# A change to a kernel

A Trainium2 kernel in raw Bass. Each change is traced through the code before it is run; then its result is given, and at the end why.

## The inputs

From the reference program:

~~~python
D_MODEL = 1024
BATCH = 1
SEQ = 2048
DEPTH = 1
POOL_WIDTH = D_MODEL
POOL_GROUPS = 4
POOL_GROUP_WIDTH = POOL_WIDTH // POOL_GROUPS
POOL_WINDOWS = (2, 4, 8, 16)
GLA_HEADS = 4
GLA_KEY_WIDTH = D_MODEL // 2
GLA_VALUE_WIDTH = D_MODEL
GLA_HEAD_K = GLA_KEY_WIDTH // GLA_HEADS
GLA_HEAD_V = GLA_VALUE_WIDTH // GLA_HEADS
GLA_GATE_RANK = 16
GLA_GATE_NORMALIZER = 16.0
GLA_CHUNK = 64
N_BRANCHES = 2
RMS_EPS = 1e-6
IN_SPLITS = (POOL_WIDTH, POOL_WIDTH, GLA_KEY_WIDTH, GLA_KEY_WIDTH, GLA_VALUE_WIDTH, GLA_VALUE_WIDTH, GLA_GATE_RANK, GLA_GATE_RANK, D_MODEL, D_MODEL)
IN_WIDTH = sum(IN_SPLITS)
kernel_name = "hybrid_pool_gla_gated_block"
_drawn_inputs = setup_inputs
def setup_inputs(seed: int = 0) -> dict:
    key = jax.random.key(seed)
    ks = jax.random.split(key, 20)
    def nrm(k, shape, scale):
        return jax.random.normal(k, shape, jnp.float32) * scale
    L = DEPTH
    return {
        "x": nrm(ks[0], (BATCH, SEQ, D_MODEL), 1.0),
        "c": nrm(ks[1], (BATCH, D_MODEL), 1.0),
        "w_ada": nrm(ks[2], (L, D_MODEL, 3 * D_MODEL), 0.5 * D_MODEL ** -0.5),
        "b_ada": nrm(ks[3], (L, 3 * D_MODEL), 0.02),
        "g_pre": 1.0 + nrm(ks[4], (L, D_MODEL), 0.02),
        "g_post": 1.0 + nrm(ks[5], (L, D_MODEL), 0.02),
        "w_in": nrm(ks[6], (L, D_MODEL, IN_WIDTH), D_MODEL ** -0.5),
        "pool_w": nrm(ks[7], (L, POOL_GROUPS, POOL_GROUP_WIDTH, POOL_GROUP_WIDTH), POOL_GROUP_WIDTH ** -0.5),
        "pool_scale": 1.0 + nrm(ks[8], (L, POOL_WIDTH), 0.02),
        "gk_up_fwd": nrm(ks[9], (L, GLA_GATE_RANK, GLA_KEY_WIDTH), GLA_GATE_RANK ** -0.5),
        "gk_bias_fwd": nrm(ks[10], (L, GLA_KEY_WIDTH), 0.02),
        "gk_up_bwd": nrm(ks[11], (L, GLA_GATE_RANK, GLA_KEY_WIDTH), GLA_GATE_RANK ** -0.5),
        "gk_bias_bwd": nrm(ks[12], (L, GLA_KEY_WIDTH), 0.02),
        "gla_norm_g": 1.0 + nrm(ks[13], (L, GLA_HEAD_V), 0.02),
        "w_proj_pool": nrm(ks[14], (L, POOL_WIDTH, D_MODEL), POOL_WIDTH ** -0.5),
        "w_proj_gla": nrm(ks[15], (L, GLA_VALUE_WIDTH, D_MODEL), GLA_VALUE_WIDTH ** -0.5),
        "w_out": nrm(ks[16], (L, D_MODEL, D_MODEL), D_MODEL ** -0.5),
    }
def setup_inputs(seed=0):
    import zlib
    import numpy as np
    out = dict(_drawn_inputs(seed))
    spreads = {}
    factors = {'g_pre': 5.643,
     'g_post': 22.443,
     'pool_scale': 26.478,
     'gk_bias_fwd': 64.0,
     'gk_bias_bwd': 64.0,
     'gla_norm_g': 64.0}
    for name, (base, spread) in spreads.items():
        noise = np.random.default_rng([zlib.crc32(name.encode()), seed]).standard_normal(out[name].shape)
        drawn = base * np.exp(spread * noise) if base else spread * noise
        out[name] = jnp.asarray(drawn.astype(out[name].dtype))
    for name, factor in factors.items():
        out[name] = (out[name] * factor).astype(out[name].dtype)
    return out
~~~

## The kernel

This version passes the check below. Parts that the changes do not touch are left out, as marked.

~~~python
import numpy as np
import concourse.bass as bass
from concourse import mybir
F32 = mybir.dt.float32
F32R = mybir.dt.float32r
BF16 = mybir.dt.bfloat16
I32 = mybir.dt.int32
ALU = mybir.AluOpType
ACT = mybir.ActivationFunctionType
ds = bass.ds
P = 128
T = 2048
D = 1024
KT = D // P
NB = T // 512
HEADS = 4
# ... lines 17 to 19 left out
UPH = T // UNIT
UNITS = HEADS * UPH
# ... lines 22 to 24 left out
GROUPS = 4
WINDOWS = (2, 4, 8, 16)
PAD = max(WINDOWS) // 2
# ... lines 28 to 30 left out
M_PIN, M_PGATE, M_BGP, M_BGG, M_Q, M_K, M_LR = 0, 8, 16, 24, 32, 36, 40
M_ALL = 41
V_C, V_BADA, V_GPRE, V_PSCALE, V_GKB, V_GNORM, V_GPOST = 0, 8, 32, 40, 48, 56, 58
V_ROWS = 66
START = 2
ENGINES = 5
def build(nc, x, c, w_ada, b_ada, g_pre, g_post, w_in, pool_w, pool_scale, gk_up_fwd, gk_bias_fwd,
# ... lines 38 to 50 left out
    def sem(name):
        return nc.alloc_semaphore(name)
    proj = nc.dram_tensor("proj", (M_ALL, P, T), F32).ap()
    decayed = nc.dram_tensor("decayed", (UNITS, P, 4, UNIT), F32).ap()
    v_ch = nc.dram_tensor("v_ch", (HEADS * NB, 2, P, 512), F32).ap()
    gate_ch = nc.dram_tensor("gate_ch", (HEADS * NB, 2, P, 512), F32).ap()
# ... lines 57 to 59 left out
    merged = nc.dram_tensor("merged", (KT, P, T), F32).ap()
# ... lines 61 to 74 left out
    weights_at = keep.at
# ... lines 76 to 80 left out
    h_hi = big("h_hi", [P, KT, T], F32R)
    h_lo = big("h_lo", [P, KT, T], F32R)
    above = big.at
# ... lines 84 to 93 left out
    tile_out = r1("tile_out", [P, 2, T])
# ... lines 95 to 138 left out
    gate_row = Region(limit // 64 * 64 - 4 * D)("gate_row", [P, D])
    r4 = Region(above)
# ... lines 141 to 145 left out
    rw = Region(weights_at)
    pw_in = rw("pw_in", [P, GROUPS, 2, 256])
    pw_hi = rw("pw_hi", [P, GROUPS, 2, 256], F32R)
    pw_lo = rw("pw_lo", [P, GROUPS, 2, 256], F32R)
    assert r4.at <= limit // 64 * 64 - 4 * D
    r5 = Region(above)
    src_in = r5("src_in", [P, 2, T])
    y_out = r5("y_out", [P, 2, T])
    sig_at_sbuf = r5.at
    sig_in = r5("sig_in", [P, 2, T])
    r7 = Region(low)
    wo_hi = r7("wo_hi", [P, KT, D], F32R)
    wo_lo = r7("wo_lo", [P, KT, D], F32R)
    m_in = [r7(f"m_in{s}", [P, KT, P]) for s in range(2)]
    m_hi = [r7(f"m_hi{s}", [P, KT, P], F32R) for s in range(2)]
    m_lo = [r7(f"m_lo{s}", [P, KT, P], F32R) for s in range(2)]
    x_in = [r7(f"x_in{s}", [P, D]) for s in range(2)]
    fin = [r7(f"fin{s}", [P, D]) for s in range(2)]
# ... lines 164 to 171 stand in the diff
    swept, credits_given = sem("swept"), sem("credits_given")
    early = []
    def sem01(name):
        early.append(nc.alloc_semaphore(name))
        return early[-1]
    unused = iter(early)
    def again(name):
        return next(unused)
    consts_ready = sem01("consts_ready")
    rows_loaded = sem01("rows_loaded")
    rows_cleared = sem01("rows_cleared")
    vecs_turned, vecs_ready, c_ready = sem01("vecs_turned"), sem01("vecs_ready"), sem01("c_ready")
    ada_loaded = [sem01(f"ada_loaded{s}") for s in range(4)]
    ada_used, ada_step, mod_part, mod_ready = sem01("ada_used"), sem01("ada_step"), sem01("mod_part"), sem01("mod_ready")
    x_loaded = [sem01(f"x_loaded{s}") for s in range(3)]
    sumsq_ready, var_ready, std_ready, rstd_ready = sem01("sumsq_ready"), sem01("var_ready"), sem01("std_ready"), sem01("rstd_ready")
    xn_ready, x_turned, x_used = sem01("xn_ready"), sem01("x_turned"), sem01("x_used")
    hi_ready, full_ready, lo_ready = sem01("hi_ready"), sem01("full_ready"), sem01("lo_ready")
    lo_ready_dve = sem01("lo_ready_dve")
    w_loaded = [sem01(f"w_loaded{s}") for s in range(2)]
    w_hi_ready = sem01("w_hi_ready")
    w_ready = sem01("w_ready")
    product_done = sem01("product_done")
    ps_free = [sem01(f"ps_free{s}") for s in range(2)]
    tile_ready, tile_scaled = sem01("tile_ready"), sem01("tile_scaled")
    tile_stored = [sem(f"tile_stored{s}") for s in range(2)]
    tile_free = [sem01(f"tile_free{s}") for s in range(2)]
    decay_free = sem01("decay_free")
    lr_loaded, gk_loaded, q_loaded, k_loaded = sem01("lr_loaded"), sem01("gk_loaded"), sem01("q_loaded"), sem01("k_loaded")
    gk_cleared = sem01("gk_cleared")
    abs_done, expneg_done, logsig_ready = sem01("abs_done"), sem01("expneg_done"), sem01("logsig_ready")
# ... lines 203 to 215 stand in the diff
        eng.drain().then_inc(swept, 1)
        eng.wait_ge(swept, ENGINES - 1)
    def wait_apart(eng, *waits):
        for s, v in waits:
            eng.wait_ge(s, v)
        eng.sem_inc(passed, 1)
    def split_product(pe, banks, lhs_hi, lhs_lo, rhs_hi, rhs_lo, k, first_k, last_k):
        for b in range(NB):
            pe.matmul(banks[:, b], lhs_hi, rhs_hi[:, k, ds(512 * b, 512)], start=first_k, stop=False)
        for b in range(NB):
            pe.matmul(banks[:, b], lhs_hi, rhs_lo[:, k, ds(512 * b, 512)], start=False, stop=False)
        for b in range(NB):
            last = pe.matmul(banks[:, b], lhs_lo, rhs_hi[:, k, ds(512 * b, 512)], start=False, stop=last_k)
        return last
    kb_loaded = [sem01(f"kb_loaded{s}") for s in range(2)]
    gate_loaded = [sem01(f"gate_loaded{s}") for s in range(2)]
    gate_product, gate_sum, gate_wide_ready, gate_spread = (sem01(n) for n in (
        "gate_product", "gate_sum", "gate_wide_ready", "gate_spread"))
# ... lines 234 to 240 stand in the diff
    dec_loaded = [sem(f"dec_loaded{s}") for s in range(2)]
    gla_gate_loaded = [sem(f"gla_gate_loaded{s}") for s in range(2)]
    scores_done, attn_done = sem("scores_done"), sem("attn_done")
    states_product = sem("states_product")
    kf_copied, score_copied, score_ready = sem("kf_copied"), sem("score_copied"), sem("score_ready")
    sf_ready, zf_ready = sem("sf_ready"), sem("zf_ready")
    ss_ready, sd_ready, rs_ready, normed, o_turned, og_ready = (sem(n) for n in (
        "ss_ready", "sd_ready", "rs_ready", "normed", "o_turned", "og_ready"))
    og_stored = [sem(f"og_stored{s}") for s in range(2)]
    pooled_loaded = [again(f"pooled_loaded{s}") for s in range(2)]
    pg_loaded = [again(f"pg_loaded{s}") for s in range(2)]
# ... lines 252 to 257 stand in the diff
    pj_hi_ready, pj_ready, pj_product = again("pj_hi_ready"), again("pj_ready"), again("pj_product")
    sig_loaded = [again(f"sig_loaded{e}") for e in range(2)]
    y_loaded = [again(f"y_loaded{e}") for e in range(2)]
    gated, summed = again("gated"), again("summed")
# ... lines 262 to 269 stand in the diff
    m_hi_ready, m_ready, out_product = again("m_hi_ready"), again("m_ready"), again("out_product")
    ss7_ready, var7_ready, sd7_ready, rs7_ready, normed7, fin_ready = (again(n) for n in (
        "ss7_ready", "var7_ready", "sd7_ready", "rs7_ready", "normed7", "fin_ready"))
    out_stored = [sem(f"out_stored{s}") for s in range(2)]
    QK_USES = 1 + 2 * HEADS
    CLASSES = ("p_in", "p_gate", "decay_fwd", "v", "gla_gate", "decay_bwd", "bg_pool", "bg_gla")
    TILES = [n for n in CLASSES if not n.startswith("decay")]
    COLUMN = {"p_in": C_PIN, "p_gate": C_PGATE, "v": C_V, "gla_gate": C_GGATE, "bg_pool": C_BGP, "bg_gla": C_BGG}
    TILE_AT = {"p_in": M_PIN, "p_gate": M_PGATE, "bg_pool": M_BGP, "bg_gla": M_BGG}
    FUNC = {"p_in": ACT.Copy, "p_gate": ACT.Silu, "v": ACT.Copy, "gla_gate": ACT.Silu,
            "bg_pool": ACT.Sigmoid, "bg_gla": ACT.Sigmoid}
    USES, WTILES = len(CLASSES), len(TILES)
    IN_SLOT = [(QK_USES + 1) // 2, QK_USES // 2]
    w_in_v = w_in[0].rearrange("(k p) n -> p k n", p=P)
    def slot(p):
        return (QK_USES + p) % 2
    def in_slot(p, j, each):
        return IN_SLOT[slot(p)] + (each // 2) * j + sum(slot(q) == slot(p) for q in range(p))
    def use_of(t):
        return CLASSES.index(TILES[t])
    def banks(s):
# ... lines 291 to 296 stand in the diff
        def _(sp):
            sp.wait_ge(rows_cleared, 1)
            for at, n, src in ((V_C, 8, c), (V_BADA, 24, b_ada), (V_GPRE, 8, g_pre), (V_PSCALE, 8, pool_scale),
# ... lines 300 to 312 left out
            barrier(sp, 1)
            with sp.Fori(0, HEADS) as h:
# ... lines 315 to 318 left out
            def load_tile(t, j):
                sp.wait_ge(w_ready, START + QK_USES + WTILES * j + t - 1)
                sp.dma_start(stage[:, slot(t)], w_in_v[:, :, ds(COLUMN[TILES[t]] + P * j, P)]).then_inc(w_loaded[slot(t)], 16)
            with sp.Fori(0, HEADS) as h:
                with sp.Fori(0, 2) as s:
# ... lines 324 to 334 left out
                    sp.dma_start(q_half[:, :], proj[M_Q + h, :, ds(HALF * s, HALF)]).then_inc(q_loaded, 16)
                    sp.dma_start(k_half[:, :], proj[M_K + h, :, ds(HALF * s, HALF)]).then_inc(k_loaded, 16)
                    for t in range(2, WTILES):
                        load_tile(t, j)
            barrier(sp, 2)
            def load_group(b, g, back):
                if back is not None:
                    wait_apart(sp, (kv_turned, back))
                n = 2 * HEADS * 2 - 1 - g - 2 * b
# ... lines 344 to 347 left out
            for m in range(2):
                sp.dma_start(gate_w[:, m], ada_v[:, :, 2 * D + P * m:2 * D + P * m + P]).then_inc(gate_loaded[m], 16)
            with sp.Fori(0, UNITS // 8 - 1) as b:
# ... lines 351 to 354 left out
            def load_gates(n, g):
                sp.dma_start(gate_u[g][:, :, :], gate_ch[n].rearrange("a p t -> p a t")).then_inc(gla_gate_loaded[g], 16)
# ... lines 357 to 362 stand in the diff
            for m in range(2, KT):
# ... lines 364 to 369 stand in the diff
                    wait_apart(sp, (attn_done, START + 4 * n + 4))
                    load_decayed(n + 2, g)
                    store_units(n, g)
# ... lines 373 to 380 stand in the diff
                sp.dma_start(stage[:, e], wt_v[:, :, ds(P * m, P)]).then_inc(pj_loaded[e], 16)
            def load_pooled(b, g):
                s = g % 2
                sp.wait_ge(pooled_ready, START + GROUPS * b + g - 1)
                sp.dma_start(pooled_in[s][:, :, :], pooled_ch[2 * g:2 * g + 2, :, ds(512 * b, 512)]
                             .rearrange("a p t -> p a t")).then_inc(pooled_loaded[s], 16)
                sp.wait_ge(pa_ready, START + GROUPS * b + g - 1)
                sp.dma_start(pg_in[s][:, :, :], proj[M_PGATE + 2 * g:M_PGATE + 2 * g + 2, :, ds(512 * b, 512)]
# ... lines 389 to 398 stand in the diff
            def load_gate(r, m, e):
                sp.wait_ge(gated, START + KT * r + m - 1)
                sp.dma_start(sig_in[:, e], proj[(M_BGP, M_BGG)[r] + m]).then_inc(sig_loaded[e], 16)
                if r == 1:
                    sp.wait_ge(summed, START + m - 1)
                    sp.dma_start(src_in[:, e], y_pool[m]).then_inc(y_loaded[e], 16)
            for r in range(2):
                if r == 1:
                    sp.wait_ge(src_ready, KT)
                    for e in range(2):
                        sp.wait_ge(y_stored[e], 16 * (KT // 2))
                for e in range(2):
                    load_gate(r, e, e)
                with sp.Fori(1, KT // 2) as i:
                    for e in range(2):
                        m = 2 * i + e
                        sp.wait_ge(pj_ready, KT * r + m - 1)
                        load_weights(r, m, e)
                        load_gate(r, m, e)
                if r == 0:
                    for e in range(2):
                        sp.wait_ge(pj_ready, KT + e - 1)
                        load_weights(1, e, e)
            wo_v = w_out[0].rearrange("(k p) n -> k p n", p=P)
            def load_wo(k):
                sp.dma_start(wo_in[k][:, :], wo_v[k]).then_inc(wo_loaded[k], 16)
            sp.wait_ge(pj_ready, 2 * KT - 1)
            load_wo(0)
            sp.wait_ge(pj_ready, 2 * KT)
            load_wo(1)
            sp.wait_ge(pj_product, 2 * KT - 1)
            load_wo(2)
            load_wo(3)
# ... lines 432 to 452 stand in the diff
                    wait_apart(sp, (fin_ready, n + 1))
                    sp.dma_start(out[0, ds(P * n, P), :], fin[e][:, :]).then_inc(out_stored[e], 16)
                    load_tokens(n + 2, e)
            for e in range(2):
                n = T // P - 2 + e
                sp.wait_ge(fin_ready, n + 1)
                sp.dma_start(out[0, P * n:P * n + P, :], fin[e][:, :]).then_inc(out_stored[e], 16)
            for e in range(2):
                sp.wait_ge(out_stored[e], 16 * (1 + T // P // 2))
            barrier(sp, 6)
        @block.tensor
        def _(pe):
            pe.sem_inc(product_done, START)
            pe.wait_ge(consts_ready, 1)
            pe.wait_ge(rows_loaded, 16 * 8)
            pe.transpose(ps[:, 7, 0:P], rows[:, :], ident[:, :]).then_inc(vecs_turned, 1)
            for n in range(8):
                pe.wait_ge(ada_step, 2 * KT * (n // 2 + 1))
                for m in range(2):
                    last = pe.matmul(ps[:, 6, 2 * n + m:2 * n + m + 1], ada_acc[:, n, P * m:P * m + P],
                                     ones[:, 0:1], start=True, stop=True)
                last.then_inc(ada_used, 1)
            for g in range(4):
                pe.wait_ge(xn_ready, g + 1)
                for k in range(KT):
# ... lines 478 to 480 left out
                    for t in range(4):
                        last = pe.transpose(ps[:, n % 4, P * t:P * t + P], xin[:, g % 3, t, P * k:P * k + P], ident[:, :])
                    last.then_inc(x_turned, 1)
            barrier(pe, 1)
            def tile_product(s):
                for k in range(KT):
                    last = split_product(pe, banks(s), w_hi[s][:, k], w_lo[s][:, k], h_hi, h_lo, k, k == 0, k == KT - 1)
# ... lines 488 to 496 left out
            with pe.Fori(0, 2 * HEADS) as j:
                for p, name in enumerate(CLASSES):
                    s = slot(p)
                    pe.wait_ge(ps_free[s], in_slot(p, j, USES) + 1)
                    if name in TILES:
                        t = TILES.index(name)
                        pe.wait_ge(w_ready, START + QK_USES + WTILES * j + t + 1)
                        for k in range(KT):
                            last = split_product(pe, banks(s), w_hi[slot(t)][:, k], w_lo[slot(t)][:, k],
                                                 h_hi, h_lo, k, k == 0, k == KT - 1)
                    else:
# ... lines 508 to 511 left out
                        for b in range(2):
                            last = pe.matmul(banks(s)[:, b], gk_up[:, d, :], lr_half[:, 512 * b:512 * b + 512],
# ... lines 514 to 516 left out
            def kv_turn(n, g, q, s):
                pe.wait_ge(kv_copied, START + n - 1)
                pe.transpose(ps[:, s, 0:P], kb_in[g][:, q, :], ident[:, :])
                for half in range(2):
                    last = pe.transpose(ps[:, s, P + P * half:2 * P + P * half],
# ... lines 522 to 535 left out
            for m in range(KT):
                pe.wait_ge(gate_loaded[m % 2], 16 * (m // 2 + 1))
                for k in range(KT):
                    last = pe.matmul(ps[:, 4, m:m + 1], gate_w[:, m % 2, k, :], c_act[:, k:k + 1],
# ... lines 540 to 542 left out
            for k in range(KT):
                last = pe.matmul(ps[:, 5 + k // 4, P * (k % 4):P * (k % 4) + P], gate_wide[:, k, :], ident[:, :],
# ... lines 545 to 547 left out
            def scores(b, e):
# ... lines 549 to 553 left out
                for d in range(2):
                    last = pe.matmul(ps[:, s, P + P * d:2 * P + P * d], dec_u[g][:, q, 2 + d, :], dec_u[g][:, q, d, :],
# ... lines 556 to 569 left out
            def turn(b, e):
# ... lines 571 to 573 left out
                for half in range(2):
                    last = pe.transpose(ps[:, 6 + s, P * half:P * half + P], o_n[s][:, P * half:P * half + P], ident[:, :])
                last.then_inc(o_turned, 1)
            def units(b, first=False, last=False):
                for e in range(8):
                    if e < 7:
                        scores(b, e + 1)
                    elif not last:
# ... lines 582 to 585 left out
                    elif not first:
                        turn(b - 1, 7)
            scores(0, 0)
            units(0, first=True)
            with pe.Fori(1, UNITS // 8 - 1) as b:
                units(b)
            units(UNITS // 8 - 1, last=True)
# ... lines 593 to 599 stand in the diff
                    pe.wait_ge(pooled_ready, START + GROUPS * b + g + 1)
                    pe.wait_ge(pa_ready, START + GROUPS * b + g - 1)
                    for dh in range(2):
                        cols = slice(P * dh, P * dh + P)
                        bank = ps[:, 2 * s + dh]
                        for a in range(2):
                            pe.matmul(bank, pw_hi[:, g, a, cols], pooled_hi[s][:, a, :], start=(a == 0), stop=False)
                            pe.matmul(bank, pw_hi[:, g, a, cols], pooled_lo[s][:, a, :], start=False, stop=False)
                            last = pe.matmul(bank, pw_lo[:, g, a, cols], pooled_hi[s][:, a, :], start=False, stop=(a == 1))
                    last.then_inc(pool_product, 1)
            barrier(pe, 5)
            for r in range(2):
                with pe.Fori(0, KT // 2) as i:
                    for e in range(2):
                        m = 2 * i + e
                        pe.wait_ge(pj_ready, KT * r + m + 1)
                        pe.wait_ge(gated, START + KT * r + m - 1)
                        for k in range(KT):
# ... lines 618 to 637 stand in the diff
            act.wait_ge(vecs_ready, 1)
            act.activation(c_act[:, :], vecs[:, V_C:V_C + KT], ACT.Silu).then_inc(c_ready, 1)
            def square(g, t):
                if g or t:
                    act.wait_ge(sumsq_ready, 4 * g + t)
                act.activation(flat(ps[:, 4:6]), xin[:, g % 3, t], ACT.Square,
# ... lines 644 to 714 left out
            def copies(b, e):
# ... lines 716 to 720 left out
                act.activation(score[s][:, :], ps[:, s, P:2 * P], ACT.Copy).then_inc(score_copied, 1)
                act.wait_ge(zf_ready, START + n)
                act.activation(sf[s][:, :], zf[1 - s][:, :], ACT.Copy, scale=into[:, 0, ds(n, 1)]).then_inc(sf_ready, 1)
            def head_norm(b, e):
# ... lines 725 to 727 left out
                act.activation(o_sq[s][:, :], ps[:, 4 + s, 0:HEAD_V], ACT.Square, accum_out=o_ss[s][:, 0:1]).then_inc(ss_ready, 1)
# ... lines 729 to 731 left out
            def units(b, last=False):
                for e in range(8):
                    if e < 7:
                        copies(b, e + 1)
                    elif not last:
# ... lines 737 to 739 left out
            act.wait_ge(zf_cleared, 1)
            copies(0, 0)
            with act.Fori(0, UNITS // 8 - 1) as b:
                units(b)
            units(UNITS // 8 - 1, last=True)
# ... lines 745 to 751 stand in the diff
                act.wait_ge(pool_product, START + GROUPS * b + g - 1)
                act.activation(pooled_hi[s][:, :, :], pooled_in[s][:, :, :], ACT.Copy).then_inc(pooled_hi_ready, 1)
            def split_result(b, g):
                act.wait_ge(pa_ready, START + GROUPS * b + g + 1)
                act.activation(h_hi[:, 2 * g:2 * g + 2, ds(512 * b, 512)], pa[g % 2][:, :, :], ACT.Copy).then_inc(pa_hi_ready, 1)
            split_pooled(0, 0)
            with act.Fori(0, NB - 1) as b:
                for g in range(GROUPS):
                    split_pooled(*((b, g + 1) if g + 1 < GROUPS else (b + 1, 0)))
                    split_result(b, g)
            for g in range(GROUPS):
                if g + 1 < GROUPS:
                    split_pooled(NB - 1, g + 1)
                split_result(NB - 1, g)
            def load_source(k):
                u = k // 2 * NB
# ... lines 768 to 786 stand in the diff
                act.activation(m_hi[e][:, :, :], m_in[e][:, :, :], ACT.Copy).then_inc(m_hi_ready, 1)
            def row_root(n, e):
                act.wait_ge(out_product, START + n + 1)
                act.activation(fin_sq[e][:, :], flat(ps[:, 2 * e:2 * e + 2]), ACT.Square,
                               accum_out=fin_s[e][:, 0:1]).then_inc(ss7_ready, 1)
                act.wait_ge(ss7_ready, n + 1)
# ... lines 793 to 799 stand in the diff
                split_tokens(2 * i + 2, 0, i + 1)
                row_root(2 * i + 1, 1)
            split_tokens(LAST + 1, 1, LAST // 2)
            row_root(LAST, 0)
            row_root(LAST + 1, 1)
            barrier(act, 6)
        @block.vector
        def _(dve):
            for s in (w_ready, decayed_ready, zb_ready, sb_ready, kv_copied, score_ready, kf_copied, zf_ready, normed,
                      o_turned, sd_ready, rs_ready, sf_ready, og_ready, attn_done, states_product, kv_product):
                dve.sem_inc(s, START)
            for s in (*ps_free, *tile_free, decay_free):
                dve.sem_inc(s, 1)
            for s in (*og_stored, *out_stored):
                dve.sem_inc(s, 16)
            dve.wait_ge(vecs_turned, 1)
            dve.tensor_copy(vecs[:, :], ps[:, 7, 0:P]).then_inc(vecs_ready, 1)
# ... lines 817 to 819 left out
            def inverse_rms(g):
                dve.wait_ge(sumsq_ready, 4 * g + 4)
                cols = slice(4 * g, 4 * g + 4)
                dve.tensor_scalar(rstd[:, cols], sumsq[:, cols], 1.0 / D, EPS, ALU.mult, ALU.add).then_inc(var_ready, 1)
# ... lines 824 to 826 left out
                for t in range(4):
                    last = dve.tensor_scalar(xin[:, g % 3, t], xin[:, g % 3, t], rstd[:, 4 * g + t:4 * g + t + 1], None, ALU.mult)
# ... lines 829 to 875 left out
            def split_weights(s, hi_sem, ready_sem, count):
                dve.tensor_copy(w_hi[s][:, :, :], stage[:, s]).then_inc(hi_sem, 1)
                dve.wait_ge(hi_sem, count + 1)
                dve.tensor_tensor(w_lo[s][:, :, :], stage[:, s], w_hi[s][:, :, :].bitcast(F32), ALU.subtract).then_inc(ready_sem, 1)
# ... lines 880 to 984 left out
            def units(b, first=False, last=False):
                for e in range(8):
                    if e < 7:
                        choose(b, e + 1)
                    elif not last:
# ... lines 990 to 994 left out
                    elif not first:
                        gate(b - 1, 7)
            dve.memset(zf[1][:, :], 0.0).then_inc(zf_cleared, 1)
            dve.wait_ge(zf_cleared, 1)
            choose(0, 0)
            units(0, first=True)
            with dve.Fori(1, UNITS // 8 - 1) as b:
                units(b)
            units(UNITS // 8 - 1, last=True)
            gate(UNITS // 8 - 1, 7)
            barrier(dve, 4)
            for s in (gated, summed, out_product, normed7, pooled_ready, pa_ready, pool_product, pa_split):
                dve.sem_inc(s, START)
# ... lines 1008 to 1015 stand in the diff
                dve.tensor_tensor(pooled_lo[s][:, :, :], pooled_in[s][:, :, :], pooled_hi[s][:, :, :].bitcast(F32),
                                  ALU.subtract).then_inc(pooled_ready, 1)
            def gate_result(b, g):
                s = g % 2
                dve.wait_ge(pool_product, START + GROUPS * b + g + 1)
# ... lines 1021 to 1026 stand in the diff
                    split_pooled(*((b, g + 1) if g + 1 < GROUPS else (b + 1, 0)))
                    gate_result(b, g)
            for g in range(GROUPS):
# ... lines 1030 to 1041 stand in the diff
                dve.wait_ge(y_free[e], KT // 2 * r + i + 1)
                dve.tensor_tensor(y_out[:, e], flat(banks(e)), sig_in[:, e], ALU.mult).then_inc(gated, 1)
                if r == 1:
# ... lines 1045 to 1064 stand in the diff
            dve.wait_ge(y_free[1], KT)
            for b in range(NB):
                cols = slice(512 * b, 512 * b + 512)
# ... lines 1068 to 1078 stand in the diff
                dve.reciprocal(fin_s[e][:, 2:3], fin_s[e][:, 1:2]).then_inc(rs7_ready, 1)
                dve.wait_ge(rs7_ready, n + 1)
                dve.wait_ge(out_stored[e], 16 * i + 16)
                dve.scalar_tensor_tensor(fin[e][:, :], flat(ps[:, 2 * e:2 * e + 2]), fin_s[e][:, 2:3], gate_row[:, :],
                                         ALU.mult, ALU.mult).then_inc(normed7, 1)
                dve.wait_ge(normed7, START + n + 1)
# ... lines 1085 to 1091 stand in the diff
                split_tokens(2 * i + 2, 0)
                finish(2 * i + 1, 1, i)
            split_tokens(LAST + 1, 1)
            finish(LAST, 0, LAST // 2)
            finish(LAST + 1, 1, LAST // 2)
            barrier(dve, 6)
        @block.gpsimd
        def _(pool):
# ... lines 1100 to 1105 left out
            pool.memset(edge[:, :, :], 1.0).then_inc(pool_consts, 1)
            pool.wait_ge(pool_consts, 1)
# ... lines 1108 to 1116 left out
            for n in range(0, 4 * KT, 2):
# ... lines 1118 to 1121 left out
                pool.tensor_tensor(h_lo[:, k, cols], h_full[n % 4][:, :], h_hi[:, k, cols].bitcast(F32),
                                   ALU.subtract).then_inc(lo_ready, 1)
            barrier(pool, 1)
            pool.memset(gk_up[:, :, :], 0.0).then_inc(gk_cleared, 1)
            pool.memset(dec_in[:, :, 0:1], 0.0)
# ... lines 1127 to 1142 stand in the diff
                    def store_tile(t):
                        name = TILES[t]
                        if name in ("p_gate", "gla_gate"):
                            wait_apart(pool, (tile_scaled, 2 * j + t // 2 + 1))
                        else:
                            pool.wait_ge(tile_ready, QK_USES + WTILES * j + t + 1)
                        a = tile_out[:, slot(t)]
                        if name in ("v", "gla_gate"):
                            dst = (v_ch if name == "v" else gate_ch)[ds(NB * h, NB), s2].rearrange("b p t -> p b t")
                            a = a.rearrange("p (b t) -> p b t", t=512)
# ... lines 1153 to 1160 stand in the diff
                        pool.wait_ge(q_loaded, 16 * j + 16)
                        pool.wait_ge(k_loaded, 16 * j + 16)
                        pool.tensor_tensor(q_dec[:, :], q_dec[:, :], q_half[:, :], ALU.mult)
# ... lines 1164 to 1170 left out
                        pool.sem_inc(decay_free, 1)
                    store_tile(0)
                    store_tile(1)
                    apply_decay(0)
                    store_tile(2)
                    store_tile(3)
# ... lines 1177 to 1183 stand in the diff
                first = PAD if s == 0 else 0
                lo = HALF * s - PAD + first
                hi = min(HALF * s + HALF + PAD, T)
                pool.dma_start(pu[n % 3][:, first:first + hi - lo], proj[M_PIN + m, :, lo:hi]).then_inc(pu_loaded[n % 3], 16)
# ... lines 1188 to 1252 left out
def kernel(**inputs):
# ... lines 1254 to 1259 left out
    for name in _INS:
        a = _np.ascontiguousarray(inputs[name])
        arrays[f"in_{name}"] = a
        args.append(nc.dram_tensor(f"in_{name}", a.shape, _mybir.dt.from_np(a.dtype), kind="ExternalInput").ap())
# ... lines 1264 to 1267 left out
~~~

## The check

Each version is built for the chip and then run in the instruction-level simulator with its race detector on. The run must end, and the outputs must be finite and agree with the reference within bounds. A version can fail by a data race, a semaphore race, a deadlock, NaN or inf, wrong values, a read of memory that it has not written, or a refusal by the build. The simulator fills memory that was never written with NaN and refuses most reads of bytes that still belong to an earlier tile. The race detector takes semaphore waits and drains, with what follows from them, as order. Queue order serves between TensorE's matmuls and transposes, except in the row-tile case below; on another engine it does not order a compute instruction's write after an earlier compute instruction's read, whatever the distance. It also counts as data races, when nothing orders them, two engines on one PSUM bank and 32-partition quadrant, reads included; two matmuls from different row tiles of one tiling mode into one bank and quadrant; and two Pool instructions in which different Q7 cores both read or both write the same 16 partitions, the cores being counted from each operand's start partition. A wait on an engine's compute instruction covers its earlier compute instructions. Most reads of SBUF or PSUM bytes last written under another tensor's name are refused, padding included.

## Change 1, to the kernel above

~~~diff
--- before.py
+++ after.py
@@ -164,8 +164,7 @@
     fin_sq = [r7(f"fin_sq{s}", [P, D]) for s in range(2)]
     fin_s = [r7(f"fin_s{s}", [P, 4]) for s in range(2)]
     assert r7.at <= above
-    wo_at = [weights_at + 4 * D * i for i in (0, 1, 2, 4)] + [sig_at_sbuf, sig_at_sbuf + 4 * D] + \
-            [weights_at + 4 * D * i for i in (3, 5)]
+    wo_at = [weights_at + 4 * D * i for i in (0, 1, 2, 4)] + [sig_at_sbuf, sig_at_sbuf + 4 * D, above, above + 4 * D]
     wo_in = [Region(at)(f"wo_in{k}", [P, D]) for k, at in enumerate(wo_at)]
     ps = nc.alloc_psum_tensor("ps", [P, 8, 512], F32).ap()
     step_done, cleared, passed = sem("step_done"), sem("cleared"), sem("passed")
@@ -203,13 +202,13 @@
     min_done, la_done, scan_done, centred = sem01("min_done"), sem01("la_done"), sem01("scan_done"), sem01("centred")
     exps_ready, decayed_ready = sem01("exps_ready"), sem01("decayed_ready")
     qd_stored, kd_stored = sem("qd_stored"), sem("kd_stored")
-    def barrier(eng, step):
-        eng.drain().then_inc(step_done, 1)
+    def barrier(eng, step, storing=False):
+        if storing:
+            eng.sem_inc(step_done, 1)
+        else:
+            eng.drain().then_inc(step_done, 1)
         eng.wait_ge(step_done, ENGINES * (step if step < 3 else step - 1))
         if step == 4:
-            if eng.engine == nc.sync.engine:
-                for s in early:
-                    eng.sem_clear(s).then_inc(cleared, 1)
             eng.wait_ge(cleared, len(early))
             eng.sem_inc(passed, 1)
     def sweep_barrier(eng):
@@ -234,7 +233,7 @@
     into_sum, into_ready = sem01("into_sum"), sem01("into_ready")
     kv_turned, kv_copied, kv_product = sem01("kv_turned"), sem01("kv_copied"), sem01("kv_product")
     zb_ready, sb_ready = sem01("zb_ready"), sem01("sb_ready")
-    zb_cleared, zf_cleared, pool_consts = sem01("zb_cleared"), sem01("zf_cleared"), sem01("pool_consts")
+    zb_cleared, zf_cleared, pool_consts = sem01("zb_cleared"), sem("zf_cleared"), sem01("pool_consts")
     pu_loaded = [sem(f"pu_loaded{s}") for s in range(3)]
     pu_stored = [sem(f"pu_stored{s}") for s in range(3)]
     pool_step = sem("pool_step")
@@ -252,6 +251,7 @@
     pw_loaded, pw_hi_ready, pw_ready = again("pw_loaded"), again("pw_hi_ready"), again("pw_ready")
     pooled_hi_ready, pooled_ready, pool_product = again("pooled_hi_ready"), again("pooled_ready"), again("pool_product")
     pa_ready, pa_hi_ready, pa_split = again("pa_ready"), again("pa_hi_ready"), again("pa_split")
+    h_tile_used = again("h_tile_used")
     src_loaded = [again(f"src_loaded{e}") for e in range(2)]
     src_hi, src_ready = again("src_hi"), again("src_ready")
     pj_loaded = [again(f"pj_loaded{e}") for e in range(2)]
@@ -262,8 +262,8 @@
     y_stored = [sem(f"y_stored{e}") for e in range(2)]
     y_free = [again(f"y_free{e}") for e in range(2)]
     wo_loaded = [again(f"wo_loaded{k}") for k in range(KT)]
-    tail_ready = again("tail_ready")
-    tail_stored = sem("tail_stored")
+    tail_ready, m_head_loaded = again("tail_ready"), again("m_head_loaded")
+    tail_stored = [again(f"tail_stored{b}") for b in range(NB)]
     wo_hi_ready, wo_ready = again("wo_hi_ready"), again("wo_ready")
     m_loaded = [again(f"m_loaded{s}") for s in range(2)]
     x7_loaded = [again(f"x7_loaded{s}") for s in range(2)]
@@ -291,6 +291,11 @@
         return ps[:, 4 * s:4 * s + 4]
     def flat(a):
         return a.rearrange("p b n -> p (b n)")
+    def wait_h_tile(eng, r, k):
+        if k < KT - 1:
+            eng.wait_ge(h_tile_used, (KT - 1) * (KT * r + KT - 1) + k + 1)
+        else:
+            eng.wait_ge(pj_product, KT * r + KT)
     block = nc.Block()
     with block:
         @block.sync
@@ -357,6 +362,8 @@
             def store_units(n, g):
                 wait_apart(sp, (og_ready, START + 4 * n + 4))
                 sp.dma_start(gla_out[n].rearrange("a p t -> p a t"), o_g[g][:, :, :]).then_inc(og_stored[g], 16)
+            for s in range(2):
+                sp.wait_ge(tile_stored[s], 16 * (IN_SLOT[s] + WTILES // 2 * 2 * HEADS))
             for g in range(2):
                 load_decayed(g, g)
                 load_gates(g, g)
@@ -364,6 +371,8 @@
                 sp.wait_ge(gate_product, m - 1)
                 sp.dma_start(gate_w[:, m % 2], ada_v[:, :, 2 * D + P * m:2 * D + P * m + P]).then_inc(gate_loaded[m % 2], 16)
             sweep_barrier(sp)
+            for s in early:
+                sp.sem_clear(s).then_inc(cleared, 1)
             with sp.Fori(0, UNITS // 8 - 1) as b:
                 for g in range(2):
                     n = 2 * b + g
@@ -373,8 +382,6 @@
                     load_gates(n + 2, g)
             for g in range(2):
                 store_units(UNITS // 4 - 2 + g, g)
-            for g in range(2):
-                sp.wait_ge(og_stored[g], 16 * (1 + UNITS // 8))
             barrier(sp, 4)
             def load_weights(r, m, e):
                 wt_v = (w_proj_pool, w_proj_gla)[r][0].rearrange("(k p) n -> p k n", p=P)
@@ -389,10 +396,12 @@
                              .rearrange("a p t -> p a t")).then_inc(pg_loaded[s], 16)
             sp.wait_ge(credits_given, 1)
             sp.dma_start(pw_in[:, :, :, :], pool_w[0].rearrange("g (a p) n -> p g a n", p=P)).then_inc(pw_loaded, 16)
+            for g in range(2):
+                sp.wait_ge(og_stored[g], 16 * (1 + UNITS // 8))
             with sp.Fori(0, NB) as b:
                 for g in range(GROUPS):
                     load_pooled(b, g)
-            sp.wait_ge(pw_ready, 1)
+            sp.wait_ge(pw_ready, GROUPS)
             for e in range(2):
                 load_weights(0, e, e)
             barrier(sp, 5)
@@ -432,21 +441,26 @@
             sp.wait_ge(gated, START + 2 * KT - 1)
             load_wo(4)
             load_wo(5)
-            sp.wait_ge(pj_product, 2 * KT)
+            sp.wait_ge(summed, START + KT - 1)
             load_wo(6)
             load_wo(7)
             def load_tokens(n, e):
                 sp.dma_start(m_in[e][:, :, :], merged[:, :, ds(P * n, P)].rearrange("k p t -> p k t")).then_inc(m_loaded[e], 16)
                 sp.dma_start(x_in[e][:, :], x[0, ds(P * n, P), :]).then_inc(x7_loaded[e], 16)
+            sp.wait_ge(y_stored[0], 16 * KT)
+            sp.wait_ge(y_stored[1], 16 * (KT - 1))
+            wait_h_tile(sp, 1, 0)
+            sp.dma_start(m_in[0][:, 0:KT - 1, :], merged[0:KT - 1, :, 0:P].rearrange("k p t -> p k t")).then_inc(m_head_loaded, 16)
             for b in range(NB):
                 sp.wait_ge(tail_ready, b + 1)
-                sp.dma_start(merged[KT - 1, :, 512 * b:512 * b + 512], y_out[:, 1, 512 * b:512 * b + 512]).then_inc(tail_stored, 16)
+                sp.dma_start(merged[KT - 1, :, 512 * b:512 * b + 512], y_out[:, 1, 512 * b:512 * b + 512]).then_inc(tail_stored[b], 16)
                 if b == 0:
-                    sp.wait_ge(y_stored[0], 16 * KT)
-                    sp.wait_ge(y_stored[1], 16 * (KT - 1))
-            sp.wait_ge(tail_stored, 16 * NB)
-            for e in range(2):
-                load_tokens(e, e)
+                    sp.wait_ge(tail_stored[0], 16)
+                    sp.dma_start(m_in[0][:, KT - 1, :], merged[KT - 1, :, 0:P]).then_inc(m_loaded[0], 16)
+                    sp.dma_start(x_in[0][:, :], x[0, 0:P, :]).then_inc(x7_loaded[0], 16)
+                    load_tokens(1, 1)
+            for b in range(1, NB):
+                sp.wait_ge(tail_stored[b], 16)
             with sp.Fori(0, T // P // 2 - 1) as i:
                 for e in range(2):
                     n = 2 * i + e
@@ -593,7 +607,7 @@
             turn(UNITS // 8 - 1, 7)
             barrier(pe, 4)
             pe.wait_ge(credits_given, 1)
-            pe.wait_ge(pw_ready, 1)
+            pe.wait_ge(pw_ready, GROUPS)
             with pe.Fori(0, NB) as b:
                 for g in range(GROUPS):
                     s = g % 2
@@ -618,20 +632,28 @@
                             if r == 1:
                                 pe.wait_ge(src_ready, k + 1)
                             last = split_product(pe, banks(e), w_hi[e][:, k], w_lo[e][:, k], h_hi, h_lo, k, k == 0, k == KT - 1)
+                            if k < KT - 1:
+                                last.then_inc(h_tile_used, 1)
                         last.then_inc(pj_product, 1)
-            with pe.Fori(0, T // P // 2) as i:
-                for e in range(2):
-                    n = 2 * i + e
-                    pe.wait_ge(m_ready, n + 1)
-                    pe.wait_ge(normed7, START + n - 1)
-                    for k in range(KT):
+            def token_product(n, e, ready, first=False):
+                pe.wait_ge(m_ready, ready)
+                pe.wait_ge(normed7, START + n - 1)
+                for k in range(KT):
+                    if first:
                         pe.wait_ge(wo_ready, k + 1)
-                        for lhs, rhs in ((m_hi, wo_hi), (m_hi, wo_lo), (m_lo, wo_hi)):
-                            for b in range(2):
-                                last = pe.matmul(ps[:, 2 * e + b], lhs[e][:, k, :], rhs[:, k, 512 * b:512 * b + 512],
-                                                 start=(k == 0 and lhs is m_hi and rhs is wo_hi),
-                                                 stop=(k == KT - 1 and lhs is m_lo))
-                    last.then_inc(out_product, 1)
+                        if k == KT - 1:
+                            pe.wait_ge(m_ready, 2)
+                    for lhs, rhs in ((m_hi, wo_hi), (m_hi, wo_lo), (m_lo, wo_hi)):
+                        for b in range(2):
+                            last = pe.matmul(ps[:, 2 * e + b], lhs[e][:, k, :], rhs[:, k, 512 * b:512 * b + 512],
+                                             start=(k == 0 and lhs is m_hi and rhs is wo_hi),
+                                             stop=(k == KT - 1 and lhs is m_lo))
+                last.then_inc(out_product, 1)
+            token_product(0, 0, 1, first=True)
+            with pe.Fori(0, T // P // 2 - 1) as i:
+                token_product(2 * i + 1, 1, 2 * i + 3)
+                token_product(2 * i + 2, 0, 2 * i + 4)
+            token_product(T // P - 1, 1, T // P + 1)
             barrier(pe, 6)
         @block.scalar
         def _(act):
@@ -745,7 +767,8 @@
             barrier(act, 4)
             act.wait_ge(credits_given, 1)
             act.wait_ge(pw_loaded, 16)
-            act.activation(pw_hi[:, :, :, :], pw_in[:, :, :, :], ACT.Copy).then_inc(pw_hi_ready, 1)
+            for g in range(GROUPS):
+                act.activation(pw_hi[:, g], pw_in[:, g], ACT.Copy).then_inc(pw_hi_ready, 1)
             def split_pooled(b, g):
                 s = g % 2
                 act.wait_ge(pooled_loaded[s], 32 * b + 16 * (g // 2) + 16)
@@ -768,19 +791,26 @@
                 act.dma_start(src_in[:, k % 2].rearrange("p (u t) -> p u t", t=512),
                               gla_out[u:u + NB, k % 2].rearrange("u p t -> p u t")).then_inc(src_loaded[k % 2], 16)
             barrier(act, 5)
+            for g in range(2):
+                act.wait_ge(og_stored[g], 16 * (1 + UNITS // 8))
             for k in range(2):
                 load_source(k)
-            act.wait_ge(pj_product, KT)
             for k in range(KT):
+                wait_h_tile(act, 0, k)
                 act.wait_ge(src_loaded[k % 2], 16 * (k // 2 + 1))
                 act.activation(h_hi[:, k, :], src_in[:, k % 2], ACT.Copy).then_inc(src_hi, 1)
                 if k + 2 < KT:
                     act.wait_ge(src_ready, k + 1)
                     load_source(k + 2)
-            act.wait_ge(pj_product, 2 * KT)
             for k in range(KT):
                 act.wait_ge(wo_loaded[k], 16)
+                wait_h_tile(act, 1, k // 2)
                 act.activation(wo_hi[:, k, :], wo_in[k][:, :], ACT.Copy).then_inc(wo_hi_ready, 1)
+            wait_h_tile(act, 1, 1)
+            act.wait_ge(m_head_loaded, 16)
+            act.activation(m_hi[0][:, 0:KT - 1, :], m_in[0][:, 0:KT - 1, :], ACT.Copy).then_inc(m_hi_ready, 1)
+            act.wait_ge(m_loaded[0], 16)
+            act.activation(m_hi[0][:, KT - 1, :], m_in[0][:, KT - 1, :], ACT.Copy).then_inc(m_hi_ready, 1)
             def split_tokens(n, e, i):
                 act.wait_ge(m_loaded[e], 16 * i + 16)
                 act.wait_ge(out_product, START + n - 1)
@@ -793,7 +823,6 @@
                 act.activation(fin_s[e][:, 1:2], fin_s[e][:, 0:1], ACT.Sqrt, scale=1.0 / D,
                                bias=eps_col[:, :]).then_inc(sd7_ready, 1)
             LAST = T // P - 2
-            split_tokens(0, 0, 0)
             with act.Fori(0, T // P // 2 - 1) as i:
                 split_tokens(2 * i + 1, 1, i)
                 row_root(2 * i, 0)
@@ -1008,8 +1037,9 @@
             for s in y_free:
                 dve.sem_inc(s, 1)
             dve.sem_inc(credits_given, 1)
-            dve.wait_ge(pw_hi_ready, 1)
-            dve.tensor_tensor(pw_lo[:, :, :, :], pw_in[:, :, :, :], pw_hi[:, :, :, :].bitcast(F32), ALU.subtract).then_inc(pw_ready, 1)
+            for g in range(GROUPS):
+                dve.wait_ge(pw_hi_ready, g + 1)
+                dve.tensor_tensor(pw_lo[:, g], pw_in[:, g], pw_hi[:, g].bitcast(F32), ALU.subtract).then_inc(pw_ready, 1)
             def split_pooled(b, g):
                 s = g % 2
                 dve.wait_ge(pooled_hi_ready, GROUPS * b + g + 1)
@@ -1021,6 +1051,9 @@
                 dve.wait_ge(pg_loaded[s], 32 * b + 16 * (g // 2) + 16)
                 dve.wait_ge(pa_split, START + GROUPS * b + g - 1)
                 dve.tensor_tensor(pa[s][:, :, :], ps[:, 2 * s:2 * s + 2], pg_in[s][:, :, :], ALU.mult).then_inc(pa_ready, 1)
+            def split_next(r, m, e, i):
+                dve.wait_ge(pj_loaded[e], 16 * (KT // 2) * r + 16 * i + 16)
+                split_weights(e, pj_hi_ready, pj_ready, KT * r + m)
             split_pooled(0, 0)
             with dve.Fori(0, NB - 1) as b:
                 for g in range(GROUPS):
@@ -1030,12 +1063,10 @@
                 if g + 1 < GROUPS:
                     split_pooled(NB - 1, g + 1)
                 gate_result(NB - 1, g)
-            def split_next(r, m, e, i):
-                dve.wait_ge(pj_loaded[e], 16 * (KT // 2) * r + 16 * i + 16)
-                split_weights(e, pj_hi_ready, pj_ready, KT * r + m)
-            split_next(0, 0, 0, 0)
+                if g == 2:
+                    split_next(0, 0, 0, 0)
+            barrier(dve, 5)
             split_next(0, 1, 1, 0)
-            barrier(dve, 5)
             def gate_tile(r, m, e, i):
                 dve.wait_ge(pj_product, KT * r + m + 1)
                 dve.wait_ge(sig_loaded[e], 16 * (KT // 2) * r + 16 * i + 16)
@@ -1045,20 +1076,31 @@
                     dve.wait_ge(gated, START + KT + m + 1)
                     dve.wait_ge(y_loaded[e], 16 * i + 16)
                     dve.tensor_tensor(y_out[:, e], y_out[:, e], src_in[:, e], ALU.add).then_inc(summed, 1)
+            def split_source(k):
+                dve.wait_ge(src_hi, k + 1)
+                dve.tensor_tensor(h_lo[:, k, :], src_in[:, k % 2], h_hi[:, k, :].bitcast(F32), ALU.subtract).then_inc(src_ready, 1)
             for r in range(2):
-                if r == 1:
-                    for k in range(KT):
-                        dve.wait_ge(src_hi, k + 1)
-                        dve.tensor_tensor(h_lo[:, k, :], src_in[:, k % 2], h_hi[:, k, :].bitcast(F32), ALU.subtract).then_inc(src_ready, 1)
                 with dve.Fori(0, KT // 2 - 1) as i:
                     for e in range(2):
                         gate_tile(r, 2 * i + e, e, i)
                         split_next(r, 2 * i + e + 2, e, i + 1)
+                gate_tile(r, KT - 2, 0, KT // 2 - 1)
                 if r == 0:
-                    for e in range(2):
-                        gate_tile(0, KT - 2 + e, e, KT // 2 - 1)
-                        split_next(1, e, e, 0)
-            gate_tile(1, KT - 2, 0, KT // 2 - 1)
+                    split_next(1, 0, 0, 0)
+                    for k in range(KT - 1):
+                        split_source(k)
+                    gate_tile(0, KT - 1, 1, KT // 2 - 1)
+                    split_source(KT - 1)
+                    split_next(1, 1, 1, 0)
+            def split_wo(k):
+                dve.wait_ge(wo_hi_ready, k + 1)
+                wait_h_tile(dve, 1, KT // 2 + k // 2)
+                dve.tensor_tensor(wo_lo[:, k, :], wo_in[k][:, :], wo_hi[:, k, :].bitcast(F32), ALU.subtract).then_inc(wo_ready, 1)
+            for k in range(KT - 2):
+                split_wo(k)
+            dve.wait_ge(m_hi_ready, 1)
+            dve.tensor_tensor(m_lo[0][:, 0:KT - 1, :], m_in[0][:, 0:KT - 1, :], m_hi[0][:, 0:KT - 1, :].bitcast(F32),
+                              ALU.subtract).then_inc(m_ready, 1)
             dve.wait_ge(pj_product, 2 * KT)
             dve.wait_ge(sig_loaded[1], 16 * KT)
             dve.wait_ge(y_loaded[1], 16 * (KT // 2))
@@ -1068,11 +1110,13 @@
                 dve.tensor_tensor(y_out[:, 1, cols], ps[:, 4 + b], sig_in[:, 1, cols], ALU.mult).then_inc(gated, 1)
                 dve.wait_ge(gated, START + 2 * KT + b)
                 dve.tensor_tensor(y_out[:, 1, cols], y_out[:, 1, cols], src_in[:, 1, cols], ALU.add).then_inc(tail_ready, 1)
-            for k in range(KT):
-                dve.wait_ge(wo_hi_ready, k + 1)
-                dve.tensor_tensor(wo_lo[:, k, :], wo_in[k][:, :], wo_hi[:, k, :].bitcast(F32), ALU.subtract).then_inc(wo_ready, 1)
+            for k in range(KT - 2, KT):
+                split_wo(k)
+            dve.wait_ge(m_hi_ready, 2)
+            dve.tensor_tensor(m_lo[0][:, KT - 1, :], m_in[0][:, KT - 1, :], m_hi[0][:, KT - 1, :].bitcast(F32),
+                              ALU.subtract).then_inc(m_ready, 1)
             def split_tokens(n, e):
-                dve.wait_ge(m_hi_ready, n + 1)
+                dve.wait_ge(m_hi_ready, n + 2)
                 dve.tensor_tensor(m_lo[e][:, :, :], m_in[e][:, :, :], m_hi[e][:, :, :].bitcast(F32), ALU.subtract).then_inc(m_ready, 1)
             def finish(n, e, i):
                 dve.wait_ge(sd7_ready, n + 1)
@@ -1085,7 +1129,6 @@
                 dve.wait_ge(x7_loaded[e], 16 * i + 16)
                 dve.tensor_tensor(fin[e][:, :], fin[e][:, :], x_in[e][:, :], ALU.add).then_inc(fin_ready, 1)
             LAST = T // P - 2
-            split_tokens(0, 0)
             with dve.Fori(0, T // P // 2 - 1) as i:
                 split_tokens(2 * i + 1, 1)
                 finish(2 * i, 0, i)
@@ -1127,16 +1170,16 @@
             pool.memset(run_on[:, :, :], 1.0).then_inc(pool_consts, 1)
             pool.wait_ge(pool_consts, 2)
             pool.memset(run_on[:, :, 0:1], 0.0).then_inc(pool_consts, 1)
-            def store(dst, t_slot, count):
-                pool.dma_start(dst, tile_out[:, t_slot]).then_inc(tile_stored[t_slot], 16)
+            def free_slot(t_slot, count):
                 pool.wait_ge(tile_stored[t_slot], 16 * count)
                 pool.sem_inc(tile_free[t_slot], 1)
             pool.wait_ge(tile_ready, 1)
-            store(proj[M_LR], 0, 1)
+            pool.dma_start(proj[M_LR], tile_out[:, 0]).then_inc(tile_stored[0], 16)
             with pool.Fori(0, HEADS) as h:
                 for e in range(2):
                     pool.wait_ge(tile_ready, 2 * h + e + 2)
-                    store(proj[(M_Q, M_K)[e] + h], 1 - e, h + e + 1)
+                    pool.dma_start(proj[(M_Q, M_K)[e] + h], tile_out[:, 1 - e]).then_inc(tile_stored[1 - e], 16)
+                    free_slot(e, h + 1)
             with pool.Fori(0, HEADS) as h:
                 with pool.Fori(0, 2) as s2:
                     j = 2 * h + s2
@@ -1153,8 +1196,8 @@
                         else:
                             dst = proj[TILE_AT[name] + j]
                         pool.dma_start(dst, a).then_inc(tile_stored[slot(t)], 16)
-                        pool.wait_ge(tile_stored[slot(t)], 16 * in_slot(t, j, WTILES) + 16)
-                        pool.sem_inc(tile_free[slot(t)], 1)
+                        other = 1 - slot(t)
+                        free_slot(other, IN_SLOT[other] + WTILES // 2 * j + sum(slot(q) == other for q in range(t)))
                     def apply_decay(d):
                         n = 2 * j + d
                         pool.wait_ge(exps_ready, n + 1)
@@ -1177,7 +1220,7 @@
                     apply_decay(1)
                     store_tile(4)
                     store_tile(5)
-            barrier(pool, 2)
+            barrier(pool, 2, storing=True)
             JOBS = [(m, s) for m in range(KT) for s in range(2)]
             def load_half(n):
                 m, s = JOBS[n]
~~~

### Trace

1. Hunks in order.
 - `wo_at` puts `wo_in6/7` at `above`.
 - `barrier` gains `storing`; the clears of `early` move to after `sweep_barrier(sp)`; `zf_cleared` leaves `early`.
 - New reused semaphores: `h_tile_used`, `m_head_loaded`, four `tail_stored`. New helper `wait_h_tile`.
 - sp: `tile_stored` wait before `load_decayed`; `og_stored` wait moved behind barrier 4; `pw_ready` to GROUPS; head and tail loads of `m_in[0]`.
 - pe: `h_tile_used` increments, `token_product`.
 - act: `pw_hi` per group, per-tile waits, `m_hi[0]` in two parts.
 - dve: `pw_lo` per group, early `split_next(0,0)`, `split_source` interleaved, `split_wo` around the tail.
 - pool: `free_slot` frees the other slot; barrier 2 without drain.

2. Do the reused semaphores suffice? `sem01` calls add up to 32 through `w_ready`, 54 through `decayed_ready`, then 17 more without `zf_cleared`: 71. `again` calls: 13 through `pa_split`, 14 with `h_tile_used`, 31 through `y_free`, 39 with `wo_loaded`, 45 with the tails, 60 at the end. 60 <= 71.

3. Is the earlier clear ordered? sp clears after `sweep_barrier`, where four engines have drained; pool is not one of them. Pool's early increments such as `sem_inc(tile_free)` precede its `sem_inc(step_done)`, and its stores follow waits. `zf_cleared`, raised in the forward pass, now stands outside `early`. Reusers wait for `cleared` = 71 in barrier 4. Pool's pooling body is left out; its printed load uses `pu_loaded`, a plain `sem`.

4. Slot credits. Initial stores: slot 0 once for LR, then each head stores slot 1 and slot 0. h=0,e=0: store slot 1, wait slot 0 >= 16 (one issued). e=1: store slot 0, wait slot 1 >= 16. After four heads slot 0 has 5 stores and slot 1 has 4, equal to `IN_SLOT` = [5,4]. Main, j=0: `slot(0)`=1, other 0, count 5+0+0: right. t=1: other 1, count 4+0+1=5: right. t=5: other 1, count 4+3j+3: right. Each wait names every store issued to that slot, so no second DMA can fill it. Tile t+2 needs tile t's credit, given after store t+1, which needs tile t+1 and, for stores 2 and 4, the `apply_decay` ahead of it on Pool: likely no cycle in the printed order. The evacuation waits are left out.

5. The drain dropped at pool's barrier 2: a bare `sem_inc` is sequencer work, and the Trainium skill's PSUM page says such an increment is no completion signal. What can be unfinished? `v` (t=2) is awaited at t=3, `gla_gate` (t=3) at t=4, t=4 at t=5. Only the last `bg_gla` store from `tile_out[:, 0]` is open. sp awaits 16*(5+24) and 16*(4+24) before `load_decayed`, ahead of the sweep barrier. `proj` for that class is read in step 5. Whether backward-phase buffers or `pu` share bytes with `tile_out[:, 0]` is in left-out allocations.

6. `og_stored` after barrier 4: between lie only `pw_in`, `pw_hi`, `pw_lo` at `weights_at`. Pooled loads follow the wait, and act waits itself before reading `gla_out`. The place of `o_g` is left out.

7. `split_next(0,0)` at g == 2 while PE may run group 3 of the last block. `pw_hi` occupies 8K..16K past `weights_at`, 2 KiB a group; `pw_lo` 16K..24K. The slot 0 weights, by the old `wo_at` indices 2 and 4 freed after product 15, are 8K..12K and 16K..20K: groups 0 and 1. `gate_result(3,2)` waited for that product. Group 3 sits at 14K..16K and 22K..24K, disjoint. Slot 1 is written only after barrier 5. The load needs `pa_ready` >= 16, the 14th result, already done by then: no cycle.

8. `h_tile_used`: 7 per product. For r=0, k=0 the wait is 7*7+1=50, the first increment of m=7; k=6 gives 56; k=7 uses `pj_product` 8. For r=1: 106..112, then 16. PE is in order, so tile k's last reader is covered.

9. Could DVE's new order lock? r=0: after `gate_tile(0,6)`, `split_next(1,0)` needs the load gated on `pj_ready` 7, held. `split_source(0..6)` needs PE in m=7, which needs `pj_ready` 8 (split in the loop) and `gated` >= 8 (m=5). Then `gate_tile(0,7)`, then source 7 with act waiting on product 8. PE at r=1, m=0 needs `pj_ready` 9 and `gated` 9, both met. Closed.

10. New aliases. `wo_in6/7` cover `above`..+8K = `src_in[:, 0]`; sp waits `summed` >= 9 = 2+7, the sum of m=6, its last reader; the tail uses index 1. `wo_hi[k]` lies over `h_hi[k//2]`, `wo_lo[k]` over `h_hi[4+k//2]`, matching the waits if `low` is where `h_hi` begins. `m_in` falls on `h_lo[0]`, `m_hi` on `h_lo[1]`, `m_lo` on `h_lo[2]`; sp waits tile 0, act tile 1, dve has passed tile 6 by `split_wo(5)`. `x_in` is loaded after `tail_ready`, so after product 16.

11. Head and tail data: `merged[0:7]` is read after `y_stored` 8 and 7 stores. The last row's columns 0:128 and 128:256 lie in tail block 0, awaited by `tail_stored[0]`. Blocks 1..3 are awaited before later tokens. Could DVE stall at `m_hi_ready` 1 before the tail? Act needs `wo_loaded[7]` (summed 9) and `m_head_loaded` (the store of m=6); neither needs the tail.

12. PE token 0 starts on `m_ready` 1, writing banks 0-1; DVE's last read there was `gate_tile(1,6)`, earlier than that increment. The tail reads banks 4-7. k=6,7 wait for `wo_ready` 7,8, and k=7 for `m_ready` 2. Token 1 waits 3, token 15 waits 17 = T//P+1; total 2+15=17. `m_hi_ready` >= n+2 agrees. PE runs 1+14+1=16 tokens; token 2 waits `normed7` >= 3, which is finish(0). `m_hi[0]` for n=2 waits `out_product` >= 3.

13. Same-engine write after read: DVE over `pw_hi` bytes goes through PE and `pool_product`; `wo_lo` over `h_hi` goes through `src_ready`, PE and `h_tile_used`. Both are ordered by semaphores.

14. Weighing: no printed line gives a fault. The riskiest access is the slot 0 weight split while group 3 still multiplies, closed by the `pool_product` wait in `gate_result(3,2)` and the disjoint group bytes. Remaining doubt is in unprinted placements of `tile_out`, `pu` and `o_g`, where a data race would be the likeliest failure. The forecast is a pass.

Verdict before the run: it passes the check (chance of passing: 76 in 100).

### Result

The version passed the check.

## Why change 1 passed

A near version failed with a semaphore race:

~~~text
SemaphoreRace: SP (I-494) clears semaphore 179:zf_cleared from 1 to 0 but is not ordered after these increments of it, which may then land after it:
  DVE (I-5046) (incremented it to 1)
~~~

From that version to this one:

~~~diff
--- before.py
+++ after.py
@@ -203,6 +203,9 @@
     exps_ready, decayed_ready = sem01("exps_ready"), sem01("decayed_ready")
     qd_stored, kd_stored = sem("qd_stored"), sem("kd_stored")
-    def barrier(eng, step):
-        eng.drain().then_inc(step_done, 1)
+    def barrier(eng, step, storing=False):
+        if storing:
+            eng.sem_inc(step_done, 1)
+        else:
+            eng.drain().then_inc(step_done, 1)
         eng.wait_ge(step_done, ENGINES * (step if step < 3 else step - 1))
         if step == 4:
@@ -231,5 +234,5 @@
     kv_turned, kv_copied, kv_product = sem01("kv_turned"), sem01("kv_copied"), sem01("kv_product")
     zb_ready, sb_ready = sem01("zb_ready"), sem01("sb_ready")
-    zb_cleared, zf_cleared, pool_consts = sem01("zb_cleared"), sem01("zf_cleared"), sem01("pool_consts")
+    zb_cleared, zf_cleared, pool_consts = sem01("zb_cleared"), sem("zf_cleared"), sem01("pool_consts")
     pu_loaded = [sem(f"pu_loaded{s}") for s in range(3)]
     pu_stored = [sem(f"pu_stored{s}") for s in range(3)]
@@ -1061,5 +1064,5 @@
                     split_pooled(NB - 1, g + 1)
                 gate_result(NB - 1, g)
-                if g == 1:
+                if g == 2:
                     split_next(0, 0, 0, 0)
             barrier(dve, 5)
@@ -1218,5 +1221,5 @@
                     store_tile(4)
                     store_tile(5)
-            barrier(pool, 2)
+            barrier(pool, 2, storing=True)
             JOBS = [(m, s) for m in range(KT) for s in range(2)]
             def load_half(n):
~~~

The easiest place to break was the move of the clears. The old code ran `eng.sem_clear(s).then_inc(cleared, 1)` inside `barrier` at step 4, after all engines had reported `step_done`. So DVE's increment of `zf_cleared` was over by then. Now SP clears straight after `sweep_barrier(sp)`, before the forward pass. Any semaphore of `early` that is still raised in that pass, with nothing that orders the raise against the clear, would race with its clear.

`dve.memset(zf[1][:, :], 0.0).then_inc(zf_cleared, 1)` is such an increment, just before DVE's forward loop. In the near version `zf_cleared` came from `sem01`, so it was in the cleared list. The message says that SP "clears semaphore 179:zf_cleared from 1 to 0" and is not ordered after the DVE increment. Here `sem("zf_cleared")` takes it out of the list. The rule that a clear must be ordered after earlier increments comes from the message.

The other differing lines, `storing=True` and `g == 2`, do not touch that semaphore. Whether the near version would pass with only the rename is not run. The names taken by `again` are used after barrier 4, which waits `eng.wait_ge(cleared, len(early))`, 71 clears, against 60 names reused.

On a chip. No chip run of this version is shown, and a pass in the simulator leaves that open.

The trace in hindsight. The forecast was right. Step 3 decided it: it sets the moved clears beside `zf_cleared`, raised in the forward pass and now outside `early`. That is the near version's fault. The recount agrees: 71 in `early`, 60 reused, `h_tile_used` 50 to 56 and 106 to 112, `m_ready` ending at 17.

Step 3's claim on which engines join the sweep, and its view of Pool's pooling body, rest on left-out lines. Step 5 rests on the unseen placement of `tile_out` and `pu`, and looks only at stores, not at the last Pool compute work that the dropped drain covered. Step 6 leaves the place of `o_g` open. The pass settles these doubts for the simulator only.

To carry over. When semaphore clears move earlier in a kernel, list every semaphore in the cleared set and find its last increment and wait on each engine; any that is still used beyond the new point must leave the set, unless that use waits for the clears and counts from 0, as that of the names taken by `again` does behind barrier 4.
